# A change to a kernel

A Trainium2 kernel in raw Bass. Each change is traced through the code before it is run; then its result is given, and at the end why.

## The inputs

From the reference program:

~~~python
D_MODEL = 1024
BATCH = 1
SEQ = 256
DEPTH = 1
MIX_WIDTH = D_MODEL
MOBA_HEAD_DIM = 64
MOBA_WIDTH = MIX_WIDTH // 2
MOBA_HEADS = MOBA_WIDTH // MOBA_HEAD_DIM
MOBA_BLOCK = 256
MOBA_TOPK = 3
MOBA_Q_CHUNK = 64
GDN_HEAD_DIM = 128
GDN_WIDTH = MIX_WIDTH - MOBA_WIDTH
GDN_HEADS = GDN_WIDTH // GDN_HEAD_DIM
GDN_CONV = 4
GDN_CHUNK = 64
N_GROUPS = 4
EXPERTS_PER_GROUP = 8
EXPERT_TOPK = 2
EXPERT_FF = D_MODEL // 4
RMS_EPS = 1e-6
IN_SPLITS = (MOBA_WIDTH, MOBA_WIDTH, MOBA_WIDTH, 3 * GDN_WIDTH, GDN_WIDTH, GDN_HEADS, GDN_HEADS)
IN_PROJ_WIDTH = 3 * MOBA_WIDTH + 4 * GDN_WIDTH + 2 * GDN_HEADS
GRID_W = 64
CTX_LEN = 256
HEAD_DIM = 64
A_HEADS = 8
A_KV_HEADS = 2
A_WINDOW = 128
A_BLOCK = 128
B_HEADS = 8
NA_MAX_KH = 8
NA_KW = 16
NA_ROW_BLOCK = 2
A_WIDTH = A_HEADS * HEAD_DIM
A_KV_WIDTH = A_KV_HEADS * HEAD_DIM
B_WIDTH = B_HEADS * HEAD_DIM
MIX_WIDTH_2 = A_WIDTH + B_WIDTH
IN_COLS = A_WIDTH + 2 * A_KV_WIDTH + 3 * B_WIDTH
N_MOD = 6
ROPE_BASE = 10000.0
EPS = 1e-6
def setup_inputs(seed=0):
    out = dict(first_inputs(seed))
    for name, value in second_inputs(seed + 1).items():
        if name != "x":
            out[name + "_2"] = value
    return out
def setup_inputs(seed=0):
    import zlib
    import numpy as np
    out = dict(_drawn_inputs(seed))
    spreads = {}
    factors = {'gdn_norm': 3.549,
     'final_norm': 2.919,
     'b_mod_2': 3.455,
     'norm1_g_2': 6.725,
     'qn_a_2': 8.0,
     'kn_a_2': 8.0,
     'sink_a_2': 8.0,
     'qn_b_2': 8.0,
     'kn_b_2': 8.0,
     'rpb_b_2': 25.646,
     'on_a_2': 13.955,
     'on_b_2': 19.901,
     'norm2_g_2': 3.933}
    for name, (base, spread) in spreads.items():
        noise = np.random.default_rng([zlib.crc32(name.encode()), seed]).standard_normal(out[name].shape)
        drawn = base * np.exp(spread * noise) if base else spread * noise
        out[name] = __import__('jax').numpy.asarray(drawn.astype(out[name].dtype))
    for name, factor in factors.items():
        out[name] = (out[name] * factor).astype(out[name].dtype)
    return out
~~~

## The kernel

This version passes the check below. Parts that the changes do not touch are left out, as marked.

~~~python
from contextlib import ExitStack
import concourse.bass as bass
import numpy as np
from concourse import mybir
F32 = mybir.dt.float32
F32R = mybir.dt.float32r
I32 = mybir.dt.int32
ALU = mybir.AluOpType
ACT = mybir.ActivationFunctionType
AX = mybir.AxisListType.X
P = 128
T = 256
NB = T // P
# ... lines 14 to 20 left out
GH, GD = 4, 128
# ... lines 22 to 26 left out
SLOTS = 32
EPG = P // SLOTS
ROUNDS = T // SLOTS
PASSES = NE // EPG
GRID = 64
AH, BH, HD = 8, 8, 64
# ... lines 33 to 43 left out
MOD_LEVELS, MOD_DELTA, MOD_LAST = (0, 1, 2, 3, 4, 5, 6, 7), (8, 9, 10), 11
MOD_GATES = (4, 5, 10, 11)
CTX_C0, CTX_W = 1280, 128
def constants():
    cols, at = [], {}
# ... lines 49 to 51 left out
        at[name] = (sum(c.shape[1] for c in cols), a.shape[1])
# ... lines 53 to 70 left out
    put("slots", np.tile(np.tile(np.arange(SLOTS), EPG)[None], (P, 1)))
# ... lines 72 to 83 left out
    put("columns", np.where(ok, 0.0, -BIG).reshape(NB, P, T).transpose(1, 0, 2).reshape(P, NB * T))
# ... lines 85 to 102 left out
def two_blocks(nc, consts, where, i, out):
    with ExitStack() as ctx:
        def sb(name, shape, dt=F32):
            return ctx.enter_context(nc.sbuf_tensor(name, shape, dt))
        def sem(name):
            return ctx.enter_context(nc.semaphore(name))
        C = sb("consts", [P, consts.shape[1]])
        def c(name):
            a, n = where[name]
            return C[:, a:a + n]
# ... lines 113 to 117 left out
        for group in ((("hidden_parts", 2048, [P, 2, 2, 512]), ("unit_parts0", 8192, [P, 2, SLOT]),
# ... lines 119 to 126 left out
            with ExitStack() as place:
                for name, first, shape in group:
                    if first > end:
                        place.enter_context(nc.sbuf_tensor(f"before_{name}", [P, first - end], F32))
                    parts[name] = place.enter_context(nc.sbuf_tensor(name, shape, F32R))
                    end = first + int(np.prod(shape[1:]))
# ... lines 133 to 149 left out
        xjunk = sb("square_junk", [P, 2, 512])
        def ar(a, *dims):
            n = int(np.prod(dims))
            v = arena[:, a:a + n]
            if len(dims) == 1:
                return v
            names = "abcd"[:len(dims)]
            return v.rearrange(f"p ({' '.join(names)}) -> p {' '.join(names)}", **dict(zip(names[1:], dims[1:])))
# ... lines 158 to 178 left out
        XT = ar(12288, KD, P)
        sg, hid, hidT, CT = ar(13312, FF), ar(13568, FF), ar(13824, FF), ar(14080, NB * P)
        Pd, PdC = ar(14336, NB, EPG, SLOTS), ar(14592, NB, EPG, SLOTS)
        Ysb = ar(14848, 2, 512)
        posall, comball = ar(15872, NB, ROUNDS * NE), ar(16384, NB, ROUNDS * NE)
        ffn_bc, fin_bc = ar(16896, D), ar(17920, D)
        rt = ar(18944, 1024)
        sqc, sqx = ar(8192, NB, D), ar(22180, NB, D)
        hnc, hTc = ar(12288, NB, D), ar(22176, KD, T)
        cA = ar(24224, NB, 256)
        cB = ar(20004, NB, 1024)
        cw, cw_ka = ar(16896, KD, CTX_W), ar(10240, KD, 256)
        first_places = {5: (ar(14848, 1024), ar(15872, 1024)), 6: (ar(20004, 1024), ar(21028, 1024)),
                        7: (ar(13312, 1024), ar(25636, 1024))}
        hTx = ar(0, KD, T)
        E2, PT2 = ar(24740, 4, 512), ar(22052, 4, 512)
        sqo, sqs = ar(4096, 2, 4, P), ar(5120, 4, P)
        oT, h3T = ar(2048, KD, T), ar(0, KD, T)
        hnx = ar(4096, NB, D)
        xgain = ar(24736, NB, D)
        pA = ar(8192, NB, 768)
        pB = ar(9728, NB, 1536)
        keys_a, qaT, keys_b, qbT = ar(15360, 1, 2 * T), ar(15872, 4, T), ar(16896, 4, 2 * T), ar(18944, 4, T)
        kaT, kcaT, kbT, kcbT = keys_a[:, :, 0:T], keys_a[:, :, T:2 * T], keys_b[:, :, 0:T], keys_b[:, :, T:2 * T]
        o_scaled, share_cols, share_rows = ar(5632, 512), ar(12800, AH, HD), ar(13312, 512)
        bias = (ar(6144, BH, T), ar(0, BH, T))
# ... lines 205 to 208 left out
        grows = ar(17444, NB, 512)
        PSV = [ctx.enter_context(nc.psum_tensor(f"psv{n}", [P, 512], F32)) for n in range(3)]
        PSA = [ctx.enter_context(nc.psum_tensor(f"psa{n}", [P, 512], F32)) for n in range(3)]
        PSX = [ctx.enter_context(nc.psum_tensor(f"psx{n}", [P, 512], F32)) for n in range(2)]
        rpb_pad = nc.dram_tensor("rpb_pad", (BH, 1024), F32, kind="Internal").ap()
        out_sum_ready, out_sum_added = sem("out_sum_ready"), sem("out_sum_added")
        tokens_gained = sem("tokens_gained")
        route_gained, logits_ready = map(sem, ("route_gained", "logits_ready"))
        halves_scaled, parts_squared = sem("halves_scaled"), sem("parts_squared")
        s_ident, s_const, s_gain, s_gate, s_rows, s_small, s_wr = map(sem, ("s_ident", "s_const", "s_gain", "s_gate", "s_rows", "s_small", "s_wr"))
        s_x = [sem(f"s_x{b}") for b in range(NB)]
        s_ctx, s_fin_bc, s_ffn_bc, s_out = map(sem, ("s_ctx", "s_fin_bc", "s_ffn_bc", "s_out"))
        s_pad0, s_pad1, s_pad2, s_bias_rows, bias_done = map(sem, ("s_pad0", "s_pad1", "s_pad2", "s_bias_rows", "bias_done"))
        v_ready, v_free, a_ready, a_free = map(sem, ("v_ready", "v_free", "a_ready", "a_free"))
        mod_ready, mod_copied = sem("mod_ready"), sem("mod_copied")
        power_req, power_done, dve_chain, act_chain = map(sem, ("power_req", "power_done", "dve_chain", "act_chain"))
        moe_unit_used, moe_onehots_picked = sem("moe_unit_used"), sem("moe_onehots_picked")
        ctx_landed, ctx_ready, ctx_copied = map(sem, ("ctx_landed", "ctx_ready", "ctx_copied"))
        ctx_a_landed, ctx_a_ready, ctx_a_copied = map(sem, ("ctx_a_landed", "ctx_a_ready", "ctx_a_copied"))
        unit_landed = [sem(f"unit_landed{n}") for n in range(NS)]
        expert_landed = [sem(f"expert_landed{n}") for n in range(MU)]
        first_landed = {n: sem(f"first_landed{n}") for n in first_places}
        squares_done, rows_normed, pad_done, silu_done, conv_done, qk_squares_done, qk_normed = map(
            sem, ("squares_done", "rows_normed", "pad_done", "silu_done", "conv_done", "qk_squares_done", "qk_normed"))
        log_decay_done, decay_rows_done, decay_exp_done, decay_arg_done, decay_done, csil_ready, csil_done, softplus_req, softplus_done = map(
            sem, ("log_decay_done", "decay_rows_done", "decay_exp_done", "decay_arg_done", "decay_done", "csil_ready", "csil_done", "softplus_req",
                  "softplus_done"))
        corner_zeroed, s_swapped = sem("corner_zeroed"), sem("s_swapped")
        level_masked, moba_values_done, moba_values_copied = map(sem, ("level_masked", "moba_values_done", "moba_values_copied"))
        moba_max_done, moba_exp_done, moba_probs_done, delta_out_done, first_block_done = map(
            sem, ("moba_max_done", "moba_exp_done", "moba_probs_done", "delta_out_done", "first_block_done"))
        route_exp_req, route_exp_done, chosen_done, trips_ready = map(
            sem, ("route_exp_req", "route_exp_done", "chosen_done", "trips_ready"))
        moe_onehots_done, moe_tokens_ready, moe_tokens_copied, moe_scatter_ready, moe_scatter_copied, moe_gate_up_done, moe_silu_done, moe_hidden_done, moe_hidden_turned, moe_hidden_copied, moe_down_done, moe_down_copied, moe_sums_ready, moe_sums_added = map(
            sem, ("moe_onehots_done", "moe_tokens_ready", "moe_tokens_copied", "moe_scatter_ready", "moe_scatter_copied", "moe_gate_up_done", "moe_silu_done", "moe_hidden_done", "moe_hidden_turned", "moe_hidden_copied", "moe_down_done",
                  "moe_down_copied", "moe_sums_ready", "moe_sums_added"))
        scores2_done, exps2_done, turned2_done, probs2_copied, heads_squared = map(sem, ("scores2_done", "exps2_done", "turned2_done", "probs2_copied", "heads_squared"))
        upper_done, lower_done, columns_split = map(sem, ("upper_done", "lower_done", "columns_split"))
        gates_projected, gates_copied = sem("gates_projected"), sem("gates_copied")
        in1_upper_done, in1_lower_done = sem("in1_upper_done"), sem("in1_lower_done")
        in2_upper_done, in2_lower_done, in2_unit_used, tokens_upper_done, tokens_split = map(
            sem, ("in2_upper_done", "in2_lower_done", "in2_unit_used", "tokens_upper_done", "tokens_split"))
        last_gate_summed, last_gate_added = sem("last_gate_summed"), sem("last_gate_added")
        rows2_squared, rows2_summed, heads_turned, heads_copied = map(
            sem, ("rows2_squared", "rows2_summed", "heads_turned", "heads_copied"))
        qk2_normed, max2_done, sink_exp_done, values2_done, values2_copied = map(
            sem, ("qk2_normed", "max2_done", "sink_exp_done", "values2_done", "values2_copied"))
        sinks_shifted, shares_ready, heads_scaled, heads_summed = map(
            sem, ("sinks_shifted", "shares_ready", "heads_scaled", "heads_summed"))
        sums2_ready, halves_ready, halves_added = map(sem, ("sums2_ready", "halves_ready", "halves_added"))
        mlp_gate_summed, mlp_up_summed = sem("mlp_gate_summed"), sem("mlp_up_summed")
        mlp_bank_ready, mlp_down_done, mlp_gate_done, mlp_hidden_done, mlp_sum_done, result_done = map(
            sem, ("mlp_bank_ready", "mlp_down_done", "mlp_gate_done", "mlp_hidden_done", "mlp_sum_done", "result_done"))
# ... lines 262 to 319 left out
        for n in range(MOD_LAST):
# ... lines 321 to 327 left out
        def mod_part(n):
            return mp[:, n % 2, :] if n < MOD_LAST else t1
# ... lines 330 to 335 left out
        def first_view(n, k):
            if n in first_places:
                return first_places[n][k // 4][:, k % 4 * FF:k % 4 * FF + FF]
            return mview(n)[:, k * FF:k * FF + FF]
        def load_first_place(sp, n):
            src = w_up[n - EPG].rearrange("(p k) f -> p (k f)", k=KD)
            for m in range(2):
                sp.dma_start(first_places[n][m], src[:, m * 4 * FF:(m + 1) * 4 * FF]).then_inc(first_landed[n], 16)
        def load_expert_unit(sp, n, e0):
            if n < KD:
                up_half, e = divmod(n, EPG)
                src = (w_gate, w_up)[up_half][bass.ds(e0 + e, 1), :, :].rearrange("e (p k) f -> p (e k f)", k=KD)
                sp.dma_start(mview(n), src).then_inc(expert_landed[n], 32)
            else:
                v = mview(n).rearrange("p (e n) -> p e n", e=EPG)
                half, fc = divmod(n - KD, 2)
                src = w_down[bass.ds(e0, EPG), fc * P:(fc + 1) * P, half * 512:half * 512 + 512]
                sp.dma_start(v, src.rearrange("e p d -> p e d")).then_inc(expert_landed[n], 32)
# ... lines 354 to 361 left out
        unit512(post, w_mod, MOD_LAST * 512)
# ... lines 363 to 374 left out
        NORM_AT = {"kca": (16, 2), "kcb": (0, 8), "ka": (20, 2), "qa": (24, 8), "kb": (40, 8), "qb": (0, 8)}
        NORMED = {"kca": 1, "kcb": 2, "ka": 3, "qa": 4, "kb": 5, "qb": 6}
        SQUARED = {"kca": 1, "kcb": 2, "ka": 3, "qa": 4, "kb": 6, "qb": 8}
        def norm_cols(name):
            first, nh = NORM_AT[name]
            return first, 2 * nh
# ... lines 381 to 394 left out
        def stats_of(k):
            first = stat(8 * k) - tiles2[8 * k][2]
            return slice(first, first + 8)
# ... lines 398 to 410 left out
        at = {}
        freed, freed2 = [], []
        @block.tensor
        def _(pe):
            def split_product(o, l, r, first, last):
                pe.matmul(o, l[0], r[0], start=first, stop=False)
# ... lines 417 to 447 left out
            def turn(src):
                for kp in range(KD // 2):
                    if kp % 2 == 0:
                        turn_pair(src, kp, v_bank()).then_inc(v_ready, 1)
                    else:
                        turn_pair(src, kp, a_bank()).then_inc(a_ready, 1)
            def turn_block(src, b):
                for take, ready, k0 in ((v_bank, v_ready, 0), (a_bank, a_ready, 4)):
# ... lines 456 to 467 left out
            pe.transpose(bank[:, 0:KD], rows[0:KD, :], ident[0:KD, 0:KD]).then_inc(v_ready, 1)
# ... lines 469 to 492 left out
            def rows_split_nat(js, take, ready, blocks):
# ... lines 494 to 507 left out
                if b == NB - 1:
                    nu += 2
                    for j in js:
                        at["in1", j] = ready, nv if ready is v_ready else na
# ... lines 512 to 525 left out
            def mod_sums(n):
                pe.wait_ge(mod_copied, n + 1)
                bank = v_bank()
                if n in MOD_GATES:
                    pe.matmul(bank[:], c("sumrow"), mod_part(n), start=True, stop=True).then_inc(v_ready, 1)
                else:
# ... lines 532 to 534 left out
                    mm.then_inc(v_ready, 1)
                at["mod", n] = nv
# ... lines 537 to 541 left out
            pe.transpose(bank[:, N_ROWS:N_ROWS + 6 * KD], brow[:],
                         ident[0:6 * KD, 0:6 * KD]).then_inc(v_ready, 1)
# ... lines 544 to 562 left out
            mm.then_inc(v_ready, 1)
            rows_split_nat((5, 6), v_bank, v_ready, range(NB))
# ... lines 565 to 570 left out
            mm.then_inc(v_ready, 1)
            pe.wait_ge(decay_rows_done, 1)
            for b in range(NB):
                bank = v_bank()
                pe.matmul(bank[:], c("ones"), grows[:, b, :],
                          start=True, stop=True).then_inc(v_ready, 1)
# ... lines 577 to 582 left out
            for b in range(NB):
# ... lines 584 to 586 left out
                mm.then_inc(v_ready, 1)
# ... lines 588 to 590 left out
            mm.then_inc(v_ready, 1)
            for b in range(NB):
# ... lines 593 to 596 left out
                mm.then_inc(v_ready, 1)
# ... lines 598 to 602 left out
                mm.then_inc(v_ready, 1)
# ... lines 604 to 610 left out
            def level_w(n):
# ... lines 612 to 625 left out
                mm.then_inc(v_ready, 2)
# ... lines 627 to 645 left out
            def moba_scores(pair):
# ... lines 647 to 650 left out
                for b in range(NB):
                    n = (b + 1) * P
                    for odd in range(2):
# ... lines 654 to 656 left out
                        if b == NB - 1:
                            mm.then_inc(v_ready, 1)
            def moba_turn(h):
# ... lines 660 to 663 left out
                pe.transpose(bank[:, 2 * P:3 * P], mE[:, h % 2, 2 * P:3 * P], ident).then_inc(v_ready, 1)
                at["E", h] = nv
                return nv
            def moba_values(pair):
# ... lines 668 to 670 left out
                for m, cols, first, last in ((0, slice(0, P), True, True), (0, slice(P, T), True, False),
                                             (1, slice(P, T), False, True)):
                    for odd in range(2):
                        q0, h = MD * odd, 2 * pair + odd
                        p0 = T if m else cols.start
                        mm = pe.matmul(PSX[0][q0:q0 + MD, cols], v_nat[:, m, h * MD:(h + 1) * MD], mP[:, odd, p0:p0 + P],
                                       start=first, stop=last)
# ... lines 678 to 700 left out
            mm.then_inc(v_ready, 1)
# ... lines 702 to 707 left out
            mm.then_inc(v_ready, 1)
# ... lines 709 to 712 left out
            mm.then_inc(v_ready, 1)
# ... lines 714 to 718 left out
            mm.then_inc(v_ready, 1)
# ... lines 720 to 723 left out
            mm.then_inc(v_ready, 1)
# ... lines 725 to 729 left out
            mm.then_inc(v_ready, 1)
# ... lines 731 to 737 left out
            mm.then_inc(v_ready, 1)
# ... lines 739 to 753 left out
            for hp in range(2):
# ... lines 755 to 758 left out
                mm.then_inc(v_ready, 1)
# ... lines 760 to 772 left out
            for kp in range(2):
                turn_pair(xres, kp, v_bank()).then_inc(v_ready, 1)
# ... lines 775 to 780 left out
            for kp in range(2, 4):
                turn_pair(xres, kp, v_bank()).then_inc(v_ready, 1)
            for half in range(2):
                freed.extend([(out_sum_ready, 2 * half + 2)] * 2)
            mXT, mCT, mG, mHT, mY, mSc = PSA[0:2], PSV[0], PSV[1], PSV[2], (PSA[2], PSX[0]), (PSX[1], PSV[0])
# ... lines 786 to 790 left out
            def ctx_b(bank):
                for b in range(NB):
                    for k in range(KD):
                        mm = pe.matmul(bank[:, b * CTX_W:(b + 1) * CTX_W], hTc[:, k, b * P:(b + 1) * P], cw[:, k, :],
                                       start=(k == 0), stop=(k == KD - 1))
                mm.then_inc(ctx_ready, 1)
# ... lines 797 to 811 left out
            pe.matmul(bank[:, NE:2 * NE], c("before"), sel[:, 1, :], start=False, stop=True).then_inc(v_ready, 1)
            bank = v_bank()
            pe.matmul(bank[:, 0:NE], c("ones"), sel[:, 0, :], start=True, stop=False)
            pe.matmul(bank[:, 0:NE], c("ones"), sel[:, 1, :], start=False, stop=True).then_inc(v_ready, 1)
# ... lines 816 to 822 left out
            def expert_pass(t, first=False, context=None):
                pe.wait_ge(moe_onehots_picked, t + 1)
                if not first:
                    pe.wait_ge(moe_tokens_copied, 2 * t)
                for half in range(2):
                    for kk in range(4):
                        k = 4 * half + kk
                        for b in range(NB):
                            mm = pe.matmul(mXT[half][:, kk * P:(kk + 1) * P], h2[:, b, k * P:(k + 1) * P],
                                           Pd[:, b, :, :].rearrange("p e s -> p (e s)"), start=(b == 0), stop=(b == 1))
                    mm.then_inc(moe_tokens_ready, 1)
                if first:
                    pe.wait_ge(v_free, nv)
                else:
                    pe.wait_ge(moe_sums_added, 4 * t)
                    turn_weights(t)
                    pe.wait_ge(moe_tokens_copied, 2 * t + 1)
                    pe.wait_ge(ctx_landed, 16 * t)
                    ctx_b(mXT[0])
                    pe.wait_ge(moe_hidden_done, t)
                for up_half in range(2):
                    for n in range(4 * up_half, 4 * up_half + 4):
                        if first and n in first_places:
                            pe.wait_ge(first_landed[n], 32)
                        else:
                            pe.wait_ge(expert_landed[n], 32 * t if n in first_places else 32 * t + 32)
                    f0 = up_half * FF
                    for k in range(KD):
                        if up_half == 0 and k % 4 == 0:
                            pe.wait_ge(moe_tokens_copied, 2 * t + 1 + k // 4)
                        for e in range(EPG):
                            n = 4 * up_half + e
                            w = first_view(n, k) if first else mview(n)[:, k * FF:k * FF + FF]
                            mm = pe.matmul(mG[32 * e:32 * e + 32, f0:f0 + FF], XT[:, k, 32 * e:32 * e + 32], w,
                                           start=(k == 0), stop=(k == KD - 1))
                    mm.then_inc(moe_gate_up_done if up_half else moe_unit_used, 1)
                if first:
# ... lines 860 to 871 left out
                if not first:
# ... lines 873 to 883 left out
                for half in range(2):
                    for fc in range(2):
                        n = KD + 2 * half + fc
                        pe.wait_ge(expert_landed[n], 32 * t + 32)
                        w = mview(n).rearrange("p (e n) -> p e n", e=EPG)
                        for e in range(EPG):
# ... lines 890 to 895 left out
            expert_pass(0, first=True)
# ... lines 897 to 904 left out
            pe.wait_ge(ctx_landed, 16 * trips)
            ctx_b(PSX[1])
# ... lines 907 to 951 left out
            def turn_heads(name, src_of, heads):
                nonlocal nt
                pe.wait_ge(qk2_normed, NORMED[name])
                for cp in range(0, len(heads), 2):
# ... lines 956 to 958 left out
                    for m, cc in enumerate(heads[cp:cp + 2]):
# ... lines 960 to 969 left out
            mod_products(MOD_LAST, [unit2(9), unit2(10)], mod_freed := [])
# ... lines 971 to 978 left out
            def scores2(p):
                steps = []
                for n in (2 * p, 2 * p + 1):
# ... lines 982 to 984 left out
                    if kind == 1 and h == 0:
                        pe.wait_ge(bias_done, b + 1)
# ... lines 987 to 990 left out
                    else:
                        r0 = HD * (h % 2)
                        st = [(bank[:], qbT[r0:r0 + HD, h // 2, b * P:(b + 1) * P], keys_b[r0:r0 + HD, h // 2, :], True, False)]
                        for m in range(2):
                            i0, o0 = GRID * (m ^ n % 2), GRID * m
                            st.append((bank[o0:o0 + GRID, 0:T], c("flip")[i0:i0 + GRID, i0:i0 + GRID],
                                       bias[b][i0:i0 + GRID, h, :], False, True))
                    steps.append(st)
                for two in zip(*steps):
                    for o_, l_, r_, first, last in two:
                        mm = pe.matmul(o_, l_, r_, start=first, stop=last)
# ... lines 1002 to 1057 left out
            pe.wait_ge(mod_copied, MOD_LAST + 1)
# ... lines 1059 to 1162 left out
        def _(sp):
# ... lines 1164 to 1166 left out
            def stream(first, end):
                for n in range(first, end):
# ... lines 1169 to 1172 left out
            for name, src in (("attn", v("attn_norm").rearrange("l (c p) -> (l c) p", p=P)),
# ... lines 1174 to 1184 left out
                if src.shape[1] == HD:
                    sp.dma_start(rows[r0:r0 + 1, :].rearrange("a (t d) -> a t d", t=2),
                                 src.unsqueeze(1).broadcast_to((1, 2, HD))).then_inc(s_rows, 16)
# ... lines 1188 to 1195 left out
            sp.dma_start(head4[:, 0, :], v("A_log").broadcast_to((P, 4))).then_inc(s_small, 16)
            sp.dma_start(head4[:, 1, :], v("dt_bias").broadcast_to((P, 4))).then_inc(s_small, 16)
            for n, name in enumerate(("qn_a_2", "kn_a_2", "qn_b_2", "kn_b_2")):
                sp.dma_start(qkn[:, n, :], v(name).broadcast_to((P, HD))).then_inc(s_small, 16)
            sp.dma_start(sink[:], v("sink_a_2").broadcast_to((P, AH))).then_inc(s_small, 16)
            for which in range(2):
                c0 = (2 + 3 * which) * D
                sp.dma_start(gbc[:, which, :], v("b_mod_2")[:, c0:c0 + D].broadcast_to((P, D))).then_inc(s_gate, 16)
# ... lines 1204 to 1208 left out
            load_expert_unit(sp, 9, 0)
            stream(early, NPRE - 4)
            sp.wait_ge(v_ready, at["scores"])
            load_expert_unit(sp, 10, 0)
            stream(NPRE - 4, NPRE)
            sp.wait_ge(delta_out_done, 1)
            load_expert_unit(sp, 8, 0)
            load_expert_unit(sp, 11, 0)
            sp.dma_start(cw_ka, w_in2[:, 512:768].rearrange("(k p) n -> p k n", p=P)).then_inc(ctx_a_landed, 16)
            def ctx_columns(c0):
                return w_in2[:, bass.ds(c0, CTX_W)].rearrange("(k p) n -> p k n", p=P)
            def ring_place_free(n):
                sp.wait_ge(*freed[NPRE - NS + n])
            for n in range(4):
                ring_place_free(n)
                load_expert_unit(sp, n, 0)
            sp.wait_ge(v_ready, at["delta"])
            sp.wait_ge(delta_out_done, 1)
            load_first_place(sp, 5)
            ring_place_free(4)
            load_expert_unit(sp, 4, 0)
            sp.wait_ge(logits_ready, 1)
            load_first_place(sp, 6)
            sp.wait_ge(a_ready, at["context turned"])
            sp.wait_ge(s_pad2, 16)
            load_first_place(sp, 7)
            for n in first_places:
                ring_place_free(n)
                load_expert_unit(sp, n, EPG)
            def expert_slot_free(n, t):
                if n in (KD + 1, KD + 3):
                    sp.wait_ge(moe_down_done, 2 * t - 1 if n == KD + 1 else 2 * t)
                elif 4 <= n < KD:
                    sp.wait_ge(moe_gate_up_done, t)
                else:
                    sp.wait_ge(moe_unit_used, 3 * t + ({KD: -1, KD + 2: 0}[n] if n >= KD else -2))
            for n in range(MU):
                if n == 3:
                    sp.dma_start(cw, ctx_columns(CTX_C0 + CTX_W)).then_inc(ctx_landed, 16)
                if n not in first_places:
                    expert_slot_free(n, 1)
                    load_expert_unit(sp, n, EPG)
            sp.wait_ge(trips_ready, 1)
            trips = value_trips(sp)
            first_expert, first_column = sp.alloc_register("first_expert"), sp.alloc_register("first_column")
            with sp.Fori(2, trips) as t:
                sp.reg_mov(first_expert, (t & (PASSES - 1)) * EPG)
                e0 = sp.snap(first_expert, min_val=0, max_val=NE - EPG)
                sp.reg_mov(first_column, (t & (PASSES - 1)) * CTX_W + CTX_C0)
                c0 = sp.snap(first_column, min_val=CTX_C0, max_val=CTX_C0 + (PASSES - 1) * CTX_W)
                for n in range(MU):
                    expert_slot_free(n, t)
                    load_expert_unit(sp, n, e0)
                    if n == 3:
                        sp.dma_start(cw, ctx_columns(c0)).then_inc(ctx_landed, 16)
            sp.wait_ge(moe_gate_up_done, trips)
            sp.dma_start(cw, ctx_columns(CTX_C0)).then_inc(ctx_landed, 16)
            def bias_rows(b):
                for r2 in range(2):
                    for odd in range(2):
                        src = bass.AP(tensor=rpb_pad.tensor, offset=(7 - 2 * b - r2) * GRID + 1024 * odd,
                                      ap=[[1, GRID], [2048, BH // 2], [1, T]])
                        p0 = GRID * (r2 ^ odd)
                        heads = bias[b][p0:p0 + GRID].rearrange("p (m v) t -> p v m t", v=2)[:, odd]
                        sp.dma_start(heads, src).then_inc(s_bias_rows, 16)
            for n, (ncols, src) in enumerate(post):
                if n - NS >= len(freed2):
                    return
                if n >= NS:
                    sp.wait_ge(*freed2[n - NS])
                sp.dma_start(slot_view(NPRE + n, ncols, src), src).then_inc(unit_landed[(NPRE + n) % NS], 16)
                if n == NS - 1:
                    sp.wait_ge(moe_sums_added, 4 * trips)
                    bias_rows(0)
                if n == NS:
                    sp.wait_ge(tokens_split, NB)
                    bias_rows(1)
# ... lines 1286 to 1292 left out
        def _(act):
# ... lines 1294 to 1310 left out
            def turned(dst, scale=None, shift=None, pairs=(1, 3)):
                for kp in pairs:
                    bank = a_take()
                    for kk in range(2):
# ... lines 1315 to 1320 left out
                        else:
                            ins = act.activation(dst[:, k, :], b_, ACT.Identity, scale=scale[:, k:k + 1],
                                                 bias=shift[:, k:k + 1])
# ... lines 1324 to 1380 left out
            for n in range(4):
                bank = a_take()
                act.activation(sq[:, 2 * n:2 * n + 2, :], bank[:].rearrange("p (c t) -> p c t", c=2), ACT.Sqrt,
                               scale=(float(GD) if n < 2 else 1.0),
                               bias=(c("epsq") if n < 2 else c("epsk"))).then_inc(a_free, 1)
            act.wait_ge(softplus_req, 1)
            link(act.activation(gt[:, 1, :, :], gt[:, 1, :, :], ACT.Exp, scale=-1.0))
            act.activation(gt[:, 1, :, :], gt[:, 1, :, :], ACT.Ln, bias=c("ones")[:, 0:1])
# ... lines 1389 to 1399 left out
            def x_mod(n):
                act.wait_ge(mod_ready, n + 1)
                if n >= 2:
                    act.wait_ge(v_ready, at["mod", n - 2])
# ... lines 1404 to 1442 left out
            def moba_exp(h):
                act.wait_ge(moba_max_done, h + 1)
                if h >= 2:
                    act.wait_ge(v_ready, at["E", h - 2])
                for b in range(NB):
                    s0, n = b * P, (b + 1) * P
                    ins = act.activation(mE[:, h % 2, s0:s0 + n], mS[:, h % 2, s0:s0 + n], ACT.Exp,
                                         bias=mmax[:, 2 * (h % 2) + b:2 * (h % 2) + b + 1],
# ... lines 1451 to 1466 left out
            act.wait_ge(v_ready, at["S"])
            act.dma_start(ffn_bc, v("ffn_norm").broadcast_to((P, D))).then_inc(s_ffn_bc, 16)
            for n in MOD_DELTA[1:]:
                x_mod(n)
            act.wait_ge(v_ready, at["delta"])
# ... lines 1472 to 1477 left out
            act.dma_start(fin_bc, v("final_norm").unsqueeze(0).broadcast_to((P, D))).then_inc(s_fin_bc, 16)
# ... lines 1479 to 1491 left out
            act.wait_ge(s_pad2, 16)
            act.wait_ge(route_exp_req, 1)
            act.activation(rt[:, 136:146], rt[:, 136:146], ACT.Exp).then_inc(route_exp_done, 1)
            mXT, mCT, mG, mHT, mY = PSA[0:2], PSV[0], PSV[1], PSV[2], (PSA[2], PSX[0])
# ... lines 1496 to 1498 left out
            def expert_pass(t, first=False, context=None):
                if not first:
                    act.wait_ge(moe_gate_up_done, t)
                for half in range(2):
                    act.wait_ge(moe_tokens_ready, 2 * t + 1 + half)
                    act.activation(XT[:, 4 * half:4 * half + 4, :], mXT[half][:].rearrange("p (k s) -> p k s", k=4),
# ... lines 1505 to 1508 left out
                if not first:
# ... lines 1510 to 1514 left out
                if first:
# ... lines 1516 to 1521 left out
                def row_squares(n):
                    half, b = divmod(n, NB)
                    if n > 0 or not first:
                        act.wait_ge(parts_squared, 4 * t + n)
                    act.wait_ge(moe_sums_added, 4 * t + n + 1)
                    act.activation(xjunk[:, 0, :], xres[:, b, half * 512:half * 512 + 512], ACT.Square, scale=D ** -0.5,
                                   accum_out=part_ss[:, n:n + 1])
                    act.wait_ge(halves_scaled, 4 * t + n + 1)
                    act.activation(xjunk[:, 1, :], xgain[:, b, half * 512:half * 512 + 512], ACT.Square, scale=D ** -0.5,
# ... lines 1531 to 1536 left out
            expert_pass(0, first=True)
# ... lines 1538 to 1545 left out
            def turned_block(dst, b, scale, shift=None):
                bank = a_take()
                for kk in range(4):
# ... lines 1549 to 1552 left out
                    else:
                        ins = act.activation(d_, b_, ACT.Identity, scale=scale[:, k:k + 1], bias=shift[:, k:k + 1])
# ... lines 1555 to 1620 left out
            x_mod(MOD_LAST)
# ... lines 1622 to 1633 left out
            def exps2(n):
# ... lines 1635 to 1638 left out
                act.activation(E2[:, n % 4, :], SB[n % 4][:], ACT.Exp, bias=nm2[:, stat(n):stat(n) + 1],
# ... lines 1640 to 1691 left out
        def _(dve):
# ... lines 1693 to 1699 left out
            def v_take():
                nonlocal nv
                nv += 1
                dve.wait_ge(v_ready, nv)
# ... lines 1704 to 1735 left out
            def heads(v, n=GH):
                return v.rearrange("p (h j) -> p h j", h=n)
            def spread(v, n):
                return v.unsqueeze(2).broadcast_to((P, v.shape[1], n))
# ... lines 1740 to 1782 left out
            dtb = head4[:, 1, :].unsqueeze(1).broadcast_to((P, NB, 4))
# ... lines 1784 to 1787 left out
            vec.tensor_tensor(wr[:], wr[:], vc[:, ROWS["ffn"]:ROWS["ffn"] + KD].unsqueeze(2).broadcast_to((P, KD, NR)),
# ... lines 1789 to 1800 left out
            vec.scalar_tensor_tensor(gl[:], gt[:, 0], -1.0, alog.unsqueeze(1).broadcast_to((P, NB, 4)),
# ... lines 1802 to 1820 left out
            def mod_cols(n):
# ... lines 1822 to 1827 left out
                else:
                    vec.tensor_tensor(modT[:, 4 * n:4 * n + 4, :], bank[:, 0:8].rearrange("p (k r) -> p k r", k=4),
                                      bcol[:, 4 * n:4 * n + 4].unsqueeze(2).broadcast_to((P, 4, 2)),
                                      ALU.add).then_inc(v_free, 1)
            for b in range(NB):
                bank = v_take()
                if b == 0:
                    dve.wait_ge(log_decay_done, 2)
                    last = heads(bank[:])[:, :, P - 1]
# ... lines 1837 to 1845 left out
            for b in range(NB):
                bank = v_take()
                vec.tensor_tensor(bv[:, b], heads(bank[:]), spread(beta[:, b, :], P), ALU.mult).then_inc(v_free, 1)
            bank = v_take()
            dve.wait_ge(decay_exp_done, 2)
            vec.tensor_tensor(kdec[:], heads(bank[:]), spread(kd, P), ALU.mult).then_inc(v_free, 1)
            dve.wait_ge(decay_done, 1)
            for b in range(NB):
                bank = v_take()
                for dst, r0, c0 in ((BTc, 0, 0), (BTc, HB, HB), (BTx, 0, HB)):
                    ins = vec.tensor_tensor(dst[r0:r0 + HB, b * GH:(b + 1) * GH, :], heads(bank[:])[r0:r0 + HB, :, c0:c0 + HB],
# ... lines 1857 to 1859 left out
                vec.tensor_tensor(PT[:, b], heads(bank[:]), DU[:, b], ALU.mult).then_inc(v_free, 1)
            def level_w(n):
                outs = [v_take()[:, 0:4 * HB].rearrange("p (k j) -> p k j", k=4) for _ in range(2)]
                scale = nbeta.rearrange("p b n -> p (b n)")
                if n == LEVELS - 1:
                    for odd in range(2):
                        def every_second(v):
                            return v.rearrange("p (k two) -> p two k", two=2)[:, odd]
                        by = every_second(scale)[HB:P].unsqueeze(2).broadcast_to((HB, 4, HB))
# ... lines 1869 to 1919 left out
            vec.tensor_copy(u[:, 0], heads(bank[:])).then_inc(v_free, 1)
            bank = v_take()
            vec.tensor_copy(S1[:], heads(bank[:])).then_inc(v_free, 1)
            bank = v_take()
            vec.tensor_copy(o[:, 0], heads(bank[:])).then_inc(v_free, 1)
# ... lines 1925 to 1931 left out
            vec.tensor_tensor(o[:, 1], heads(bank[:]), spread(gam[:, 1, :], P), ALU.mult).then_inc(v_free, 1)
            bank = v_take()
            vec.tensor_copy(u[:, 1], heads(bank[:])).then_inc(v_free, 1)
# ... lines 1935 to 1937 left out
            vec.tensor_tensor(o[:, 1], o[:, 1], heads(bank[:]), ALU.add).then_inc(v_free, 1)
# ... lines 1939 to 1999 left out
            def over(v, n):
                return v.unsqueeze(2).broadcast_to((P, NB, n))
# ... lines 2002 to 2018 left out
            for b in range(NB):
                ins = vec.scalar_tensor_tensor(picked[:, b], gw[:, b].unsqueeze(2).broadcast_to((P, NG, EG)), gmw[:, b:b + 1],
# ... lines 2021 to 2038 left out
            g4 = goh.unsqueeze(3).broadcast_to((P, NB, NG, EG))
            vec.tensor_tensor(sel[:], g4, s8.unsqueeze(2).broadcast_to((P, NB, NG, EG)), ALU.mult).then_inc(chosen_done, 1)
            dve.wait_ge(power_done, ROUTE_POWER)
            for b in range(NB):
                vec.scalar_tensor_tensor(ex[:, b, 0:NG], logits[:, b, 0:NG], gm[:, b:b + 1],
                                         rstd[:, b:b + 1].broadcast_to((P, NG)), ALU.subtract, ALU.mult)
# ... lines 2045 to 2051 left out
            slots = c("slots").rearrange("p (e s) -> p e s", e=EPG).unsqueeze(1).broadcast_to((P, NB, EPG, SLOTS))
            for b in range(NB):
                ins = vec.scalar_tensor_tensor(Pd[:, b], pos[:, b, 0:EPG].unsqueeze(2).broadcast_to((P, EPG, SLOTS)), -1.0,
# ... lines 2055 to 2073 left out
            link(vec.tensor_tensor(comb[:], g4, wi.unsqueeze(2).broadcast_to((P, NB, NG, EG)), ALU.mult))
            combs = comb.rearrange("p b g e -> p b (g e)")
            mG, mHT, mSc = PSV[1], PSV[2], (PSX[1], PSV[0])
            def onehots(t, ready):
                now = posall[:, :, bass.ds(t * EPG, EPG)].unsqueeze(3).broadcast_to((P, NB, EPG, SLOTS))
                dve.wait_ge(moe_scatter_ready, ready)
                vec.tensor_tensor(Pd[:], now, slots, ALU.is_equal).then_inc(moe_onehots_picked, 1)
            def weighted(v, t):
                dve.wait_ge(moe_onehots_picked, t + 1)
                vec.tensor_tensor(PdC[:], v.unsqueeze(3).broadcast_to((P, NB, EPG, SLOTS)), Pd[:],
# ... lines 2084 to 2093 left out
            def sums(t, first=False):
                for half in range(2):
                    for b in range(NB):
                        n = 2 * half + b
                        dve.wait_ge(moe_sums_ready, 4 * t + n + 1)
                        if n > 0 or not first:
# ... lines 2100 to 2103 left out
                        if not first:
# ... lines 2105 to 2108 left out
            dve.wait_ge(s_pad2, 16)
            weighted(combs[:, :, 0:EPG], 0)
# ... lines 2111 to 2116 left out
            sums(0, first=True)
            trips = value_trips(dve)
            first_column, next_pass = dve.alloc_register("first_column"), dve.alloc_register("next_pass")
            with dve.Fori(1, trips) as t:
# ... lines 2121 to 2124 left out
                weighted(comball[:, :, bass.ds(t * EPG, EPG)], t)
# ... lines 2126 to 2155 left out
            def head_sums(name, srcs):
                nonlocal nrs
                first, nh = NORM_AT[name]
                for b, src in enumerate(srcs):
                    dve.wait_ge(rows2_squared, SQUARED[name] + b)
                    n = 2 * nh // len(srcs)
                    vec.tensor_reduce(ssn[:, first + b * n:first + (b + 1) * n], src, AX, ALU.add).then_inc(rows2_summed, 1)
# ... lines 2163 to 2169 left out
            def head_scale(name, views, gain=None):
                first, nh = NORM_AT[name]
                dve.wait_ge(power_done, at["power", name])
                for b in range(NB):
                    xv = by_heads(views[b], nh)
                    ins = vec.tensor_tensor(xv, xv, spread(rsn[:, first + b * nh:first + (b + 1) * nh], HD), ALU.mult)
                    if gain is not None:
                        link(ins)
                        tt, ta = by_heads(t0[:, 0:nh * HD], nh), by_heads(t1[:, 0:nh * HD], nh)
                        vec.tensor_tensor(tt, xv, tabs[:, 2 * gain, b, :].unsqueeze(1).broadcast_to((P, nh, HD)), ALU.mult)
                        for u_ in range(2):
                            for w_ in range(2):
                                a_, o_ = 32 * u_ + 16 * w_, 32 * u_ + 16 * (1 - w_)
                                sn = tabs[:, 2 * gain + 1, b, a_:a_ + 16].unsqueeze(1).broadcast_to((P, nh, 16))
                                ins = vec.tensor_tensor(ta[:, :, a_:a_ + 16], xv[:, :, o_:o_ + 16], sn, ALU.mult)
                        link(ins)
                        ins = vec.tensor_tensor(xv, tt, ta, ALU.add)
# ... lines 2187 to 2192 stand in the diff
                                  ALU.subtract).then_inc(tokens_split, 1)
            lower2(1)
            columns_out(PSX[1], 0, trips)
            lower2(2)
            lower2(3)
            head_sums("kca", [sq_kca.rearrange("p b (h d) -> p (b h) d", h=2)])
            head_sums("kcb", [sq_kcb.rearrange("p b (h d) -> p (b h) d", h=8)])
            for b in range(NB):
                vec.tensor_scalar(xres[:, b, :], xgain[:, b, :], both_rstd[:, b:b + 1], None,
# ... lines 2202 to 2208 left out
            for n in range(2):
                gain, by = qkn[:, n, :], (0.125, 1.0)[n]
                vec.scalar_tensor_tensor(tabs[:, 2 * n], c("cos").rearrange("p (b d) -> p b d", b=NB), by,
                                         gain.unsqueeze(1).broadcast_to((P, NB, HD)), ALU.mult, ALU.mult)
                for w_ in range(2):
                    def part(v_, w__):
                        return v_.rearrange("p (u w s) -> p u w s", u=2, w=2)[:, :, w__, :]
                    for b in range(NB):
                        ins = vec.scalar_tensor_tensor(part(tabs[:, 2 * n + 1, b, :], w_),
                                                       part(c("sin")[:, b * HD:(b + 1) * HD], w_), by,
                                                       part(gain, 1 - w_), ALU.mult, ALU.mult)
            link(ins)
            head_scale("kca", [cA[:, b, 0:128] for b in range(NB)])
            head_scale("kcb", [cB[:, b, 0:512] for b in range(NB)])
            lower2(5)
# ... lines 2224 to 2229 stand in the diff
            head_sums("kb", [by_heads(sq_rows[:, b, :], 8) for b in range(NB)])
            lower2(8)
# ... lines 2232 to 2237 stand in the diff
                vec.tensor_tensor(gv, gv, PSX[1][:], ALU.add).then_inc(last_gate_added, 1)
            def shift_sinks(k):
                dve.wait_ge(max2_done, 8 * k + 8)
                vec.tensor_tensor(den[:, stats_of(k)], sink[:], nm2[:, stats_of(k)], ALU.add).then_inc(sinks_shifted, 1)
            def shares(k):
                dve.wait_ge(exps2_done, 8 * k + 8)
                total = rs2[:, stats_of(k)]
                if k % 2 == 0:
                    dve.wait_ge(sink_exp_done, k // 2 + 1)
# ... lines 2247 to 2250 left out
                vec.tensor_copy(share_cols, total.unsqueeze(2).broadcast_to((P, AH, HD))).then_inc(shares_ready, 1)
# ... lines 2252 to 2381 left out
        def _(pool):
            nrs = 0
            pl = nc.gpsimd
            def power(dst):
# ... lines 2386 to 2388 left out
                pl.tensor_tensor(dst, dst, c("neghalf")[:, 0:dst.shape[1]], ALU.pow).then_inc(power_done, 1)
            pl.memset(csil[:], 0.0).then_inc(csil_ready, 1)
            pl.memset(convin[:, :, 0:TAPS - 1], 0.0).then_inc(pad_done, 1)
            pl.memset(padr[0:BH, :], 0.0).then_inc(s_pad0, 1)
            pool.wait_ge(s_ident, 16)
            power(rstd)
            pool.wait_ge(s_pad0, 1)
            pool.dma_start(padr[0:BH, 48:48 + 15 * 64].rearrange("h (r c) -> h r c", c=64)[:, :, 0:31],
                           i["rpb_b_2"].rearrange("l h r c -> (l h) r c")).then_inc(s_pad1, 16)
            pool.wait_ge(s_pad1, 16)
            pool.dma_start(rpb_pad, padr[0:BH, :]).then_inc(s_pad2, 16)
            pool.wait_ge(s_const, 16)
            for n in range(LEVELS - 1):
                if n == 0:
                    pool.wait_ge(v_free, at["BT"])
                if n >= 2:
                    pool.wait_ge(v_ready, at["W", n - 2])
                pl.tensor_tensor(BTm[:, n % 2], BTc[:], c(f"level{n}").unsqueeze(1).broadcast_to((P, NB * GH, HB)),
                                 ALU.mult).then_inc(level_masked, 1)
            pool.wait_ge(level_masked, LEVELS - 1)
            pl.memset(Y[HB:P].rearrange("p b h j -> p (b h) j")[:, :, 0:HB], 0.0).then_inc(corner_zeroed, 1)
            pool.wait_ge(corner_zeroed, 1)
            power(rsg)
            power(rs5[:, 0:2])
            power(rstd)
            power(both_rstd)
            for name in ("kca", "kcb", "ka", "qa", "kb", "qb"):
# ... lines 2416 to 2425 stand in the diff
_INS = ['x', 'attn_norm', 'w_in', 'conv_w', 'A_log', 'dt_bias', 'gdn_norm', 'w_out', 'ffn_norm', 'w_group',
        'w_router', 'w_gate', 'w_up', 'w_down', 'final_norm', 'c_2', 'ctx_2', 'c_ctx_2', 'w_mod_2', 'b_mod_2',
        'norm1_g_2', 'w_in_2', 'qn_a_2', 'kn_a_2', 'sink_a_2', 'qn_b_2', 'kn_b_2', 'rpb_b_2', 'on_a_2', 'on_b_2',
        'w_out_2', 'norm2_g_2', 'w_gate_2', 'w_up_2', 'w_down_2']
def kernel(**inputs):
    import concourse.bacc as _bacc
    from concourse.bass_utils import run_bass_kernel_spmd as _run
    nc = _bacc.Bacc("TRN2", target_bir_lowering=False, num_devices=1)
    consts, where = constants()
    arrays, aps = {}, {}
# ... lines 2436 to 2443 left out
~~~

## The check

Each version is built for the chip and then run in the instruction-level simulator with its race detector on. The run must end, and the outputs must be finite and agree with the reference within bounds. A version can fail by a data race, a semaphore race, a deadlock, NaN or inf, wrong values, a read of memory that it has not written, or a refusal by the build. The simulator fills memory that was never written with NaN and refuses most reads of bytes that still belong to an earlier tile.

## Change 1, to the kernel above

~~~diff
--- before.py
+++ after.py
@@ -2187,6 +2187,10 @@
                         if b == 0:
                             link(ins)
                 ins.then_inc(qk2_normed, 1)
+            def mask_bias(b):
+                mask = c("columns")[:, b * T:(b + 1) * T].unsqueeze(1).broadcast_to((P, BH, T))
+                dve.wait_ge(s_bias_rows, 64 * (b + 1))
+                vec.tensor_tensor(bias[b], bias[b], mask, ALU.add).then_inc(bias_done, 1)
             for b in range(NB):
                 dve.wait_ge(tokens_upper_done, b + 1)
                 vec.tensor_tensor(token_parts[:, 1, b], hTx[:, :, b * P:(b + 1) * P], token_parts[:, 0, b],
@@ -2224,6 +2228,7 @@
             head_scale("ka", [pA[:, b, 512:640] for b in range(NB)], 1)
             lower2(6)
             head_sums("qa", [by_heads(sq_rows[:, b, :], 8) for b in range(NB)])
+            mask_bias(0)
             lower2(7)
             dve.wait_ge(qk2_normed, NORMED["ka"])
             head_scale("qa", [pA[:, b, 0:512] for b in range(NB)], 0)
@@ -2232,6 +2237,7 @@
             head_scale("kb", [pB[:, b, 512:1024] for b in range(NB)])
             head_sums("qb", [by_heads(sq_rows[:, b, :], 8) for b in range(NB)])
             head_scale("qb", [pB[:, b, 0:512] for b in range(NB)])
+            mask_bias(1)
             def last_gate():
                 dve.wait_ge(last_gate_summed, 1)
                 gv = gbc[:, 1, 512:1024]
@@ -2416,10 +2422,6 @@
                 first, n = norm_cols(name)
                 power(rsn[:, first:first + n])
             for b in range(NB):
-                mask = c("columns")[:, b * T:(b + 1) * T].unsqueeze(1).broadcast_to((P, BH, T))
-                pool.wait_ge(s_bias_rows, 64 * (b + 1))
-                pl.tensor_tensor(bias[b], bias[b], mask, ALU.add).then_inc(bias_done, 1)
-            for b in range(NB):
                 power(rs5[:, 2 * b:2 * b + 2])
             for b in range(NB):
                 power(rstd[:, b:b + 1])
~~~

### Trace

1. Hunks in order.
 - Hunk 1 adds `mask_bias(b)` on the Vector queue. It reads `c("columns")` and `bias[b]`, waits `s_bias_rows` for 64*(b+1), writes `bias[b]` and increments `bias_done`.
 - Hunk 2 calls `mask_bias(0)` after `head_sums("qa")`, before `lower2(7)`.
 - Hunk 3 calls `mask_bias(1)` after `head_scale("qb")`, before `last_gate`.
 - Hunk 4 removes the same two adds and waits from the GpSimd queue, between the `rsn` powers and the `rs5` powers.

2. Operands. `bias = (ar(6144, BH, T), ar(0, BH, T))`, so each is [128, 8, 256], 2048 words: 6144 to 8191 and 0 to 2047. The mask slice is 256 columns of `NB * T` = 512, broadcast to (128, 8, 256). For b=1 it covers 256 to 511, inside the constant. Both inputs and the output are fp32 in SBUF starting at partition 0, so there is no quadrant mismatch. In and out of the add are the same exact view. Legal on VectorE, with the same fp32 sum.

3. Do the rows land before the read? `bias_rows(b)` loops r2 over 2 and odd over 2, giving four DMAs of 16 = 64. The waits are 64 for b=0 and 128 for b=1, the full totals.

4. Could the wait at 64 be met by a mix of both batches? Batch 1 is issued after `sp.wait_ge(tokens_split, NB)`, which does not name batch 0's completion. The Trainium skill's DMA page warns that issue order on one queue is not completion order and that two DMAs sharing a semaphore can fill the count. The exposure is real on paper. However, the diff alters neither the issue points nor the threshold: the removed Pool wait was also 64 on the same semaphore, with batch 1 equally free of it, and the checker accepted that pair. Moving the waiter adds no incrementer. This leaves a small residual doubt, not a new fault.

5. Can `mask_bias(0)` hang? SP issues `bias_rows(0)` at n == NS-1. For n < NS no `freed2` wait runs; the gate is `moe_sums_added` at 4*trips, and those sums precede this part of the Vector stream. The earlier `moe_gate_up_done` and `ctx_landed` work also belongs to the finished expert passes. Nothing there needs `lower2(7)`.

6. Can `mask_bias(1)` hang? SP needs `freed2[0]` at n == NS, then `tokens_split` at 2. The latter is incremented in the loop before `lower2(1)`. `pA` 768 plus `pB` 1536 is 2304 columns, nine units, and `unit2(9)`, `unit2(10)` come afterwards for the last modulation, so post unit 0 is an input-projection unit. Its use precedes the products behind `head_scale("qb")`, and the Vector queue has passed `lower2(8)` by then. The exact `freed2[0]` pair is left out; the printed order gives no dependence on anything after `mask_bias(1)`.

7. Does TensorE wait for something behind the mask? `scores2` waits `bias_done` at b+1 when kind is 1 and h is 0. The values become 1 after `mask_bias(0)` and 2 after `mask_bias(1)`, in one Vector stream. `NORMED["qb"]` = 6 is incremented before `mask_bias(1)`. `last_gate` and the maxima follow it, while the SP load needs neither, so no cycle closes.

8. Does an old owner of the bytes collide? `hTx = ar(0, KD, T)` fills 0 to 2047, exactly `bias[1]`. Vector reads it to build `token_parts` and increments `tokens_split`, and SP waits that before the DMA. The add waits 128 after that. For `bias[0]` the DMA timing is unchanged. Later reuse such as `h3T` at 0 is reached through TensorE score reads, themselves behind `bias_done`.

9. Constants on the new engine. Vector already reads `c("slots")` and, just earlier, `c("cos")` and `c("sin")`. `C` had one `s_const` 16 wait on Pool. Vector's own wait line is left out, yet its earlier constant reads need the same landing.

10. Removed Pool waits. Next come `power(rs5...)` and `power(rstd...)`, which write no bias bytes; each signals `power_done`, and `power_req` is incremented by producers. Pool merely runs sooner. `bias_done` now has one incrementing engine, and no `link` count changes, since the adds increment only `bias_done`. The names `vec`, `dve`, `bias`, `c` are in scope; `mask` is local.

11. Weighing. No fault is established. The riskiest new access is the Vector add into `bias[1]`, over the former `hTx`; against Vector's own reads of `hTx` it is closed by `dve.wait_ge(s_bias_rows, 64 * (b + 1))` together with SP's `tokens_split` wait. The residual risks are the hidden `freed2` entry and the shared-count wait. The forecast is a pass.

Verdict before the run: it passes the check (chance of passing: 87 in 100).

### Result

The version failed with a semaphore race.

~~~text
SemaphoreRace: DVE (I-6475) waits for semaphore $123 s_bias_rows >= 64, which can be met by SP (I-4625) (incremented it to 16), SP (I-4626) (incremented it to 32), SP (I-4627) (incremented it to 48), SP (I-4628) (incremented it to 64) and also by SP (I-4632) (incremented it to 80), SP (I-4633) (incremented it to 96), SP (I-4634) (incremented it to 112), SP (I-4635) (incremented it to 128): on hardware the wait may pass after either.
~~~

## Trying a fix

Step 4 found it: the Vector wait for 64 counts SP I-4625 to I-4628, batch 0, while I-4632 to I-4635, batch 1, follow neither it nor those landings. The repair must order batch 1 after the landings; SP can do that without waiting for Vector's add.

~~~diff
--- before.py
+++ after.py
@@ -1283,4 +1283,5 @@
                 if n == NS:
                     sp.wait_ge(tokens_split, NB)
+                    sp.wait_ge(s_bias_rows, 64)
                     bias_rows(1)
             for m in range(2 * NB):
~~~

SP now issues batch 1 only after all four increments of batch 0, so 80 to 128 cannot fill the wait for 64; the new wait is itself followed by those issues. It needs only transfers SP issued earlier, so it closes no cycle, and it takes no new semaphore. The final wait for 128 keeps its total. A hidden fault in the moved `bias_done` or in the left-out `freed2` entries remains the main risk. Chance of passing: 90 in 100.

The patched version passed the check.

The run confirms that SP's `sp.wait_ge(s_bias_rows, 64)` before `bias_rows(1)` closes the semaphore race, with no deadlock or second fault; the patched version was not run on a chip. The patch cures the fault and keeps the whole change. It adds an order: batch 1, and the unit loads SP issues after it, now wait for batch 0 to land. The try said that the repair must order batch 1 after the landings; an order after the Vector wait itself would also have met the rule. A separate semaphore for each batch, at the `s_bias_rows` declaration, was another place to mend.

## Why change 1 failed

The message reports this breach: in this kernel the Vector wait for 64 is reachable by increments ordered after neither the wait nor the increments it counts. Before the change no printed line ordered batch 1 after the GpSimd wait. That wait stood behind `power(rsn[...])` for all six names, so it likely ran later; that this hid the race is not shown.

A chip could be harmed too. The Trainium skill's DMA page says the 16 engines finish independently and that DMAs in flight sharing a semaphore can fill each other's count. Early batch 1 completions could stand in for a late engine of batch 0, and `mask_bias(0)` would add onto unlanded rows, which then overwrite the mask (not run).

The trace in hindsight. Step 4 went wrong. It named the mechanism, "The exposure is real on paper", then closed it with "the checker accepted that pair". That assumed a pass of the GpSimd wait proved the wait sound wherever it stands. The change moves the waiter to another queue and an earlier place, so that verdict did not carry over.

The printed code was enough to suspect the wait, though the `freed2[0]` entry is not printed: `sp.wait_ge(tokens_split, NB)` is the only named gate for batch 1 besides `freed2`, and the Vector queue has already satisfied it before `mask_bias(0)`. Step 3's counts are right as running totals, but they do not answer its question for b=0: 64 is half of what the semaphore receives, so the count alone does not show that batch 0 has landed.

Step 6 inferred which unit `freed2[0]` guards from widths and the `unit2` indices, and step 9 inferred the `s_const` wait; neither was proved, though the patched version ran to its end with both as they were. Step 11 called the add into `bias[1]` the riskiest access, but the fault was in the wait of `mask_bias(0)`.

To carry over. For a wait on a DMA semaphore shared by two batches, above all one that moves to another engine or place, check that the second batch cannot be issued before the first has landed or the wait for it has passed. Otherwise the wait is suspect, even if the old placement passed the simulator; adding that order or giving each batch its own semaphore cures it.
